# Stick-breaking cumulative sum on shared rounded-ones constants, and sparse-attention rotary half-swap moved from matmul to on-chip DMA with the head loop split in two

A Trainium2 kernel in Tile, reviewed for correctness before it was run.

## The reference

~~~python
import math
import jax
import jax.numpy as jnp
from jax import lax
import numpy as np
D_MODEL = 1024
BATCH = 1
SEQ = 256
DEPTH = 4
CHUNK = 64
N_MIXERS = 3
HEAD_DIM = 64
N_HEADS = D_MODEL // HEAD_DIM
D_FF = -(-8 * D_MODEL // (3 * 256)) * 256
RMS_EPS = 1e-6
ROPE_THETA = 10000.0
RW_DECAY_LORA = max(32, int(round(1.8 * D_MODEL ** 0.5 / 32)) * 32)
RW_AAA_LORA = max(32, int(round(1.8 * D_MODEL ** 0.5 / 32)) * 32)
RW_MV_LORA = max(32, int(round(1.3 * D_MODEL ** 0.5 / 32)) * 32)
RW_GATE_LORA = max(32, int(round(0.6 * D_MODEL ** 0.8 / 32)) * 32)
RW_GN_EPS = HEAD_DIM * 1e-5
SB_QBLOCK = 128
DS_TOPK_MAX = 256
DS_IDX_HEADS = 8
DS_IDX_DIM = 64
DS_QBLOCK = CHUNK
DS_IN_WIDTH = 3 * D_MODEL + DS_IDX_HEADS * DS_IDX_DIM + DS_IDX_DIM + DS_IDX_HEADS
N_RWKV = (DEPTH + 2) // 3
N_SB = (DEPTH + 1) // 3
N_DSA = DEPTH // 3
kernel_name = 'hybrid_rwkv7_stickbreak_dsa'
def rms_norm(x, g):
    xf = x.astype(jnp.float32)
    y = xf * lax.rsqrt(jnp.mean(xf * xf, axis=-1, keepdims=True) + RMS_EPS)
    return (y * g.astype(jnp.float32)).astype(x.dtype)
def rope(x, pos):
    half = x.shape[-1] // 2
    inv = 1.0 / (ROPE_THETA ** (jnp.arange(half, dtype=jnp.float32) / half))
    ang = pos.astype(jnp.float32)[:, None] * inv[None, :]
    cos = jnp.cos(ang)[None, :, None, :]
    sin = jnp.sin(ang)[None, :, None, :]
    xf = x.astype(jnp.float32)
    x1, x2 = xf[..., :half], xf[..., half:]
    return jnp.concatenate([x1 * cos - x2 * sin, x1 * sin + x2 * cos], axis=-1).astype(x.dtype)
def swiglu(h, w_gu, w_down):
    g, u = jnp.split(h @ w_gu, 2, axis=-1)
    return (jax.nn.silu(g) * u) @ w_down
def rwkv7_time_mix(h, v_first, mix, w_rkv, w0, w1, w2, a0, a1, a2, g1, g2, k_k, k_a, r_k, ln_w, ln_b, w_out, v_res):
    B, S, D = h.shape
    f32 = jnp.float32
    shifted = jnp.pad(h, ((0, 0), (1, 0), (0, 0)))[:, :-1]
    xm = h[:, :, None, :] + (shifted - h)[:, :, None, :] * mix
    rkv = jnp.einsum('bsjd,jde->bsje', xm[:, :, :3], w_rkv)
    r, k, v = rkv[:, :, 0], rkv[:, :, 1], rkv[:, :, 2]
    xv, xw, xa, xg = xm[:, :, 2], xm[:, :, 3], xm[:, :, 4], xm[:, :, 5]
    logw = -jax.nn.softplus(-(w0 + jnp.tanh(xw @ w1) @ w2).astype(f32)) - 0.5
    decay = jnp.exp(-jnp.exp(logw))
    a = jax.nn.sigmoid((a0 + (xa @ a1) @ a2).astype(f32))
    g = jax.nn.sigmoid(xg @ g1) @ g2
    v_layer = v
    if v_res is not None:
        v0, v1, v2 = v_res
        v = v + (v_first - v) * jax.nn.sigmoid(v0 + (xv @ v1) @ v2)
    def heads(t):
        return t.astype(f32).reshape(B, S, N_HEADS, HEAD_DIM)
    kk = heads(k * k_k)
    kk = kk * lax.rsqrt(jnp.maximum(jnp.sum(kk * kk, axis=-1, keepdims=True), 1e-24))
    k = k.astype(f32) * (1.0 + (a - 1.0) * k_a)
    rh, kh, vh, wh, ah = heads(r), heads(k), heads(v), heads(decay), heads(a)
    def step(state, inp):
        r_t, w_t, k_t, v_t, kk_t, a_t = inp
        sa = jnp.einsum('bhvk,bhk->bhv', state, kk_t)
        state = (state * w_t[:, :, None, :]
                 - sa[..., None] * (kk_t * a_t)[:, :, None, :]
                 + v_t[..., None] * k_t[:, :, None, :])
        return state, jnp.einsum('bhvk,bhk->bhv', state, r_t)
    def tmaj(t):
        return jnp.moveaxis(t, 1, 0)
    s0 = jnp.zeros((B, N_HEADS, HEAD_DIM, HEAD_DIM), f32)
    _, y = lax.scan(step, s0, (tmaj(rh), tmaj(wh), tmaj(kh), tmaj(vh), tmaj(kk), tmaj(ah)))
    y = jnp.moveaxis(y, 0, 1)
    mu = jnp.mean(y, axis=-1, keepdims=True)
    var = jnp.mean(jnp.square(y - mu), axis=-1, keepdims=True)
    y = ((y - mu) * lax.rsqrt(var + RW_GN_EPS)).reshape(B, S, D) * ln_w + ln_b
    y = y + (jnp.sum(rh * kh * r_k, axis=-1, keepdims=True) * vh).reshape(B, S, D)
    out = (y * g).astype(h.dtype) @ w_out
    return out, v_layer
def stick_breaking_attention(h, w_qkv, w_out):
    B, S, D = h.shape
    f32 = jnp.float32
    qkv = (h @ w_qkv).reshape(B, S, 3, N_HEADS, HEAD_DIM)
    q = qkv[:, :, 0].astype(f32) * HEAD_DIM ** -0.5
    k = qkv[:, :, 1].astype(f32)
    v = qkv[:, :, 2]
    nb = S // SB_QBLOCK
    q_blocks = jnp.moveaxis(q.reshape(B, nb, SB_QBLOCK, N_HEADS, HEAD_DIM), 1, 0)
    kpos = jnp.arange(S)
    def block(args):
        q_b, i = args
        qpos = i * SB_QBLOCK + jnp.arange(SB_QBLOCK)
        earlier = kpos[None, :] < qpos[:, None]
        z = jnp.einsum('bqhd,bshd->bhqs', q_b, k)
        log_1m = jnp.where(earlier, jax.nn.log_sigmoid(-z), 0.0)
        between = lax.cumsum(log_1m, axis=3, reverse=True) - log_1m
        att = jnp.where(earlier, jnp.exp(jax.nn.log_sigmoid(z) + between), 0.0)
        return jnp.einsum('bhqs,bshd->bqhd', att.astype(v.dtype), v)
    o = lax.map(block, (q_blocks, jnp.arange(nb)))
    o = jnp.moveaxis(o, 0, 1).reshape(B, S, D)
    return o @ w_out
def dsa_attention(h, w_in, q_norm, k_norm, w_out):
    B, S, D = h.shape
    f32 = jnp.float32
    pos = jnp.arange(S)
    c3 = 3 * D
    c4 = c3 + DS_IDX_HEADS * DS_IDX_DIM
    c5 = c4 + DS_IDX_DIM
    q, k, v, qi, ki, wi = jnp.split(h @ w_in, [D, 2 * D, c3, c4, c5], axis=-1)
    q = rope(rms_norm(q.reshape(B, S, N_HEADS, HEAD_DIM), q_norm), pos)
    k = rope(rms_norm(k.reshape(B, S, N_HEADS, HEAD_DIM), k_norm), pos)
    v = v.reshape(B, S, N_HEADS, HEAD_DIM)
    qi = rope(qi.reshape(B, S, DS_IDX_HEADS, DS_IDX_DIM), pos)
    ki = rope(ki.reshape(B, S, 1, DS_IDX_DIM), pos)[:, :, 0]
    wi = wi * (DS_IDX_HEADS ** -0.5 * DS_IDX_DIM ** -0.5)
    n_sel = min(DS_TOPK_MAX, S // 4)
    nb = S // DS_QBLOCK
    def blocks(t):
        return jnp.moveaxis(t.reshape(B, nb, DS_QBLOCK, *t.shape[2:]), 1, 0)
    kpos = jnp.arange(S)
    def block(args):
        q_b, qi_b, wi_b, i = args
        qpos = i * DS_QBLOCK + jnp.arange(DS_QBLOCK)
        visible = kpos[None, :] < ((qpos // CHUNK + 1) * CHUNK)[:, None]
        idx = jnp.einsum('bqhd,bsd->bqhs', qi_b, ki)
        score = jnp.einsum('bqh,bqhs->bqs', wi_b, jax.nn.relu(idx)).astype(f32)
        score = jnp.where(visible[None], score, -jnp.inf)
        top_val, top_idx = lax.top_k(score, n_sel)
        valid = top_val > -jnp.inf
        k_sel = jax.vmap(lambda kb, ib: kb[ib])(k, top_idx)
        v_sel = jax.vmap(lambda vb, ib: vb[ib])(v, top_idx)
        logits = jnp.einsum('bqhd,bqkhd->bhqk', q_b, k_sel).astype(f32) * HEAD_DIM ** -0.5
        logits = jnp.where(valid[:, None], logits, -jnp.inf)
        p = jax.nn.softmax(logits, axis=-1)
        return jnp.einsum('bhqk,bqkhd->bqhd', p.astype(v.dtype), v_sel)
    o = lax.map(block, (blocks(q), blocks(qi), blocks(wi), jnp.arange(nb)))
    o = jnp.moveaxis(o, 0, 1).reshape(B, S, D)
    return o @ w_out
def setup_inputs(seed: int = 0) -> dict:
    key = jax.random.key(seed)
    ks = iter(jax.random.split(key, 64))
    D, F, H, dh = D_MODEL, D_FF, N_HEADS, HEAD_DIM
    nA, nB, nC = N_RWKV, N_SB, N_DSA
    out_scale = D ** -0.5 / math.sqrt(2 * DEPTH)
    def nrm(shape, scale):
        return jax.random.normal(next(ks), shape, jnp.float32) * scale
    def unif(shape, lo, hi):
        return jax.random.uniform(next(ks), shape, jnp.float32, lo, hi)
    return {
        'x': nrm((BATCH, SEQ, D), 1.0),
        'norm_mix': 1.0 + nrm((DEPTH, D), 0.02),
        'norm_ffn': 1.0 + nrm((DEPTH, D), 0.02),
        'ffn_w_gu': nrm((DEPTH, D, 2 * F), D ** -0.5),
        'ffn_w_down': nrm((DEPTH, F, D), F ** -0.5 / math.sqrt(2 * DEPTH)),
        'rw_mix': unif((nA, 6, D), 0.0, 1.0),
        'rw_w_rkv': nrm((nA, 3, D, D), D ** -0.5),
        'rw_w0': unif((nA, D), -5.0, 1.0),
        'rw_w1': nrm((nA, D, RW_DECAY_LORA), D ** -0.5),
        'rw_w2': nrm((nA, RW_DECAY_LORA, D), 0.1 * RW_DECAY_LORA ** -0.5),
        'rw_a0': nrm((nA, D), 0.1),
        'rw_a1': nrm((nA, D, RW_AAA_LORA), D ** -0.5),
        'rw_a2': nrm((nA, RW_AAA_LORA, D), 0.3 * RW_AAA_LORA ** -0.5),
        'rw_g1': nrm((nA, D, RW_GATE_LORA), D ** -0.5),
        'rw_g2': nrm((nA, RW_GATE_LORA, D), RW_GATE_LORA ** -0.5),
        'rw_v0': 1.0 + nrm((nA - 1, D), 0.1),
        'rw_v1': nrm((nA - 1, D, RW_MV_LORA), D ** -0.5),
        'rw_v2': nrm((nA - 1, RW_MV_LORA, D), 0.3 * RW_MV_LORA ** -0.5),
        'rw_k_k': 0.85 + nrm((nA, D), 0.05),
        'rw_k_a': 1.0 + nrm((nA, D), 0.05),
        'rw_r_k': nrm((nA, H, dh), 0.1),
        'rw_ln_w': 1.0 + nrm((nA, D), 0.02),
        'rw_ln_b': nrm((nA, D), 0.02),
        'rw_w_out': nrm((nA, D, D), out_scale),
        'sb_w_qkv': nrm((nB, D, 3 * D), D ** -0.5),
        'sb_w_out': nrm((nB, D, D), out_scale),
        'ds_w_in': nrm((nC, D, DS_IN_WIDTH), D ** -0.5),
        'ds_q_norm': 1.0 + nrm((nC, dh), 0.02),
        'ds_k_norm': 1.0 + nrm((nC, dh), 0.02),
        'ds_w_out': nrm((nC, D, D), out_scale),
    }
def reference(x, norm_mix, norm_ffn, ffn_w_gu, ffn_w_down,
              rw_mix, rw_w_rkv, rw_w0, rw_w1, rw_w2, rw_a0, rw_a1, rw_a2, rw_g1, rw_g2,
              rw_v0, rw_v1, rw_v2, rw_k_k, rw_k_a, rw_r_k, rw_ln_w, rw_ln_b, rw_w_out,
              sb_w_qkv, sb_w_out,
              ds_w_in, ds_q_norm, ds_k_norm, ds_w_out):
    v_first = None
    for i in range(DEPTH):
        kind, j = i % N_MIXERS, i // N_MIXERS
        h = rms_norm(x, norm_mix[i])
        if kind == 0:
            v_res = None if j == 0 else (rw_v0[j - 1], rw_v1[j - 1], rw_v2[j - 1])
            y, v_layer = rwkv7_time_mix(h, v_first, rw_mix[j], rw_w_rkv[j], rw_w0[j], rw_w1[j], rw_w2[j],
                                        rw_a0[j], rw_a1[j], rw_a2[j], rw_g1[j], rw_g2[j],
                                        rw_k_k[j], rw_k_a[j], rw_r_k[j], rw_ln_w[j], rw_ln_b[j],
                                        rw_w_out[j], v_res)
            if j == 0:
                v_first = v_layer
        elif kind == 1:
            y = stick_breaking_attention(h, sb_w_qkv[j], sb_w_out[j])
        else:
            y = dsa_attention(h, ds_w_in[j], ds_q_norm[j], ds_k_norm[j], ds_w_out[j])
        x = x + y
        x = x + swiglu(rms_norm(x, norm_ffn[i]), ffn_w_gu[i], ffn_w_down[i])
    return x
_drawn_inputs = setup_inputs
def setup_inputs(seed=0):
    import zlib
    import numpy as np
    out = dict(_drawn_inputs(seed))
    spreads = {}
    factors = {'norm_mix': 3.384,
     'norm_ffn': 4.234,
     'rw_w1': 8.0,
     'rw_w2': 8.0,
     'rw_a0': 3.801,
     'rw_v0': 8.0,
     'rw_v1': 3.921,
     'rw_v2': 3.88,
     'rw_k_k': 5.866,
     'rw_k_a': 3.534,
     'rw_ln_w': 7.889,
     'rw_ln_b': 8.0,
     'ds_q_norm': 8.0,
     'ds_k_norm': 8.0}
    for name, (base, spread) in spreads.items():
        noise = np.random.default_rng([zlib.crc32(name.encode()), seed]).standard_normal(out[name].shape)
        drawn = base * np.exp(spread * noise) if base else spread * noise
        out[name] = jnp.asarray(drawn.astype(out[name].dtype))
    for name, factor in factors.items():
        out[name] = (out[name] * factor).astype(out[name].dtype)
    return out
~~~

## The kernel before

This version passed the check below.

Parts that the change does not touch are left out, as marked.

~~~python
import collections
import heapq
import math
import random
from contextlib import ExitStack
import numpy as np
import concourse.bass as bass
import concourse.tile as tile
from concourse import mybir
from concourse._compat import with_exitstack
F32 = mybir.dt.float32
F32R = mybir.dt.float32r
BF16 = mybir.dt.bfloat16
AF = mybir.ActivationFunctionType
ALU = mybir.AluOpType
AX = mybir.AxisListType
PSUM = bass.MemoryType.PSUM
DRAM = bass.MemoryType.DRAM
P = 128
S = 256
D = 1024
NC = D // P
NF = 11
C = 64
NCH = S // C
HD = 64
NIDX = 8
NSEL = 64
GRAN = 2048
PIECE = 1024
RAWS = 3
TS = 8
XMS = 4
NEG = -1.0e30
TINY_SS = 1e-24
DECAY = -math.exp(-0.5)
VECS = (
    [f"nm{i}" for i in range(4)]
    + [f"nf{i}" for i in range(4)]
    + [f"{n}{j}" for j in range(2) for n in ("mr", "mk", "mv", "mw", "ma", "mg", "w0", "a0", "kk", "ka", "rk", "lw", "lb")]
    + ["v0", "qn", "kn"]
)
VIDX = {n: i for i, n in enumerate(VECS)}
CONSTS = [("ident", 128), ("bones", 128), ("center", 128), ("twice", 128), ("mstrict", 64), ("mincl", 64),
          ("ntri", 128), ("nones", 128), ("msb", 128),
          ("rot", 128), ("dupi", 128), ("dupr", 128), ("cos", 256), ("sin", 256)]
COFF = {}
_o = 0
for _n, _w in CONSTS:
    COFF[_n] = (_o, _w)
    _o += _w
NCONST = _o
CSPLIT = [0, COFF["ntri"][0], COFF["rot"][0], NCONST]
class Region:
    def __init__(self, p0, p1, cols, width):
        self.p0, self.p1 = p0, p1
        cols = np.asarray(cols).ravel()
        self.lo, self.hi = int(cols.min()), int(cols.max()) + 1
        self.mask = None
        if len(cols) < self.hi - self.lo or len(np.unique(cols)) < self.hi - self.lo:
            self.mask = np.zeros(width, bool)
            self.mask[cols] = True
    def meets(self, o):
        if self.p0 >= o.p1 or o.p0 >= self.p1 or self.lo >= o.hi or o.lo >= self.hi:
            return False
        if self.mask is None and o.mask is None:
            return True
        lo, hi = max(self.lo, o.lo), min(self.hi, o.hi)
        a = True if self.mask is None else self.mask[lo:hi]
        b = True if o.mask is None else o.mask[lo:hi]
        return bool(np.any(a & b))
    def covers(self, o):
        return self.mask is None and self.p0 <= o.p0 and self.p1 >= o.p1 and self.lo <= o.lo and self.hi >= o.hi
class Buf:
# ... lines 75 to 81 left out
    def get(self):
        if self.real is None:
            kw = {} if self.slot is None else {"tag": self.slot, "bufs": 1}
            self.real = self.pool.tile(self.shape, self.dtype, name=self.name, **kw)
        return self.real
class View:
# ... lines 88 to 92 left out
    def __getitem__(self, idx):
        if not isinstance(idx, tuple):
            idx = (idx,)
        step = ("get", idx)
        if self.buf.kind == "dram":
            return self._with(step)
        a, b, _ = idx[0].indices(self.p1 - self.p0)
        return self._with(step, self.p0 + a, self.p0 + b, self.cols[idx[1:]])
    def rearrange(self, pattern, **sizes):
# ... lines 102 to 104 left out
        def parse(text):
            side, group = [], None
            for tok in text.replace("(", " ( ").replace(")", " ) ").split():
                if tok == "(":
                    group = []
# ... lines 110 to 115 left out
            return side
        left, right = map(parse, pattern.split("->"))
        dims = []
        for g, n in zip(left[1:], self.cols.shape):
            known = int(np.prod([sizes.get(t, 1) for t in g]))
            dims += [(t, sizes.get(t, n // known if len(g) > 1 else n)) for t in g]
        names = [t for t, _ in dims]
        c = self.cols.reshape([n for _, n in dims])
# ... lines 124 to 130 left out
    def real(self):
        ap = self.buf.get()
        for step, *args in self.steps:
            if step == "get":
                ap = ap[args[0]]
            elif step == "rearrange":
# ... lines 137 to 147 left out
class Op:
    def __init__(self, eng):
        self.eng, self.instrs, self.cost, self.table, self.cols = eng, [], 0.0, None, 0.0
        self.preds, self.succs, self.alts, self.warmer, self.parts, self.lead = set(), [], {}, False, False, None
        self.end, self.bufs, self.ns, self.lag, self.haste = 0.0, [], 0.0, 0.0, 0.0
class Queue:
    def __init__(self, plan, name):
        self.plan, self.name = plan, name
    def __getattr__(self, method):
        return lambda *args, **kw: self.plan.record(self.name, method, args, kw)
TABLES = {AF.Ln: "natural_log_exp_and_others", AF.Exp: "natural_log_exp_and_others", AF.Sigmoid: "sigmoid_and_others",
          AF.Tanh: "sigmoid_and_others", AF.Silu: "silu_and_others"}
ALTS = {("any", "copy"): [("scalar", "copy"), ("vector", "tensor_copy")],
        ("any", "tensor_tensor"): [("vector", "tensor_tensor")],
        ("any", "memset"): [("gpsimd", "memset"), ("vector", "memset")]}
FORMS = {
    "affine": {"scalar": lambda o, x, s, b: ("activation", (o, x, AF.Identity), {"scale": s, "bias": b}),
               "vector": lambda o, x, s, b: ("tensor_scalar", (o, x, s, b), {"op0": ALU.mult, "op1": ALU.add})},
    "square": {"scalar": lambda o, x: ("activation", (o, x, AF.Square), {}),
               "vector": lambda o, x: ("tensor_tensor", (o, x, x), {"op": ALU.mult})},
    "scale": {"scalar": lambda o, x, s: ("activation", (o, x, AF.Copy), {"scale": s}),
              "vector": lambda o, x, s: ("tensor_scalar", (o, x, s, None), {"op0": ALU.mult})},
    "over": {"scalar": lambda o, x, e, t: ("activation", (o, x, AF.Relu), {"bias": t}),
             "vector": lambda o, x, e, t: ("tensor_scalar", (o, x, e, 0.0), {"op0": ALU.subtract, "op1": ALU.max})}}
WINDOW, BUSY = 3413.0, 3300.0
WARMERS = 2
ROW = 3
GAP = 1100.0
RESERVES = (1, 2, 3, 4, 5, 6)
FORWARD, ROUNDS = 12, 30
SLACK, HASTE = 700.0, 10000.0
GAPS = (0.0, 1e3, 2e3, 5e3, 1e4, 3e4, 1e5)
SEEDS, SIGMA = (), 400.0
WAIT = {"tensor": 85.0, "vector": 55.0, "scalar": 40.0, "gpsimd": 40.0, "sync": 0.0}
FREE = ("raw", "xm")
FIRST = ("xb_0", "wh_0", "wh_1", "wh_2", "wl_0", "wl_1", "wl_2", "QC_0", "SZ_0", "PR_0", "s0_0", "s1_0", "SA_0")
LINE = 128
LEAD = {"xb_0": 32, "wh_0": 0, "SZ_0": 32}
BIAS = {"vector": 2.0}
ALPHA, MARGIN = 4.0, 2000.0
SWITCH = 95.0
STICK = 1000.0
FULL, PART, TINY, TRANS = 218.0, 81.0, 30.0, 109.0
LATENCY = {"tensor": 200, "scalar": 130, "vector": 130, "gpsimd": 110, "sync": 2000}
# ... lines 192 to 231 left out
class Plan:
# ... lines 233 to 240 left out
    def unit(self, at_once=1, ns=0.0):
        plan = self
        class Unit:
            def __enter__(self):
                plan.unit_op = Op("tensor")
                plan.unit_op.ns = ns
            def __exit__(self, *_):
                op, plan.unit_op = plan.unit_op, None
                op.cost /= at_once
                op.cost = op.ns or op.cost
                plan._add(op)
        return Unit()
    def _add(self, op):
# ... lines 254 to 256 left out
    def record(self, eng, method, args, kw):
# ... lines 258 to 263 left out
        else:
            alts = [(e, m, args, kw) for e, m in ALTS.get((eng, method), [(eng, method)])]
        if any(v.buf.kind == "psum" for v in views):
            alts = [a for a in alts if a[0] != "gpsimd"]
# ... lines 268 to 676 left out
    def emit(self, nc, counts, warmer):
# ... lines 678 to 681 left out
        for tag in FIRST:
            b = next(b for b in sorted((b for b in self.bufs if b.slot == tag and b.ops), key=lambda b: min(o.start for o in b.ops)))
            pad = (LEAD.get(tag, at % LINE) - at) % LINE
            if pad:
                b.pool.tile([P, pad // 4], F32, name=f"lead_{tag}")
# ... lines 687 to 697 left out
def trunk(ctx: ExitStack, tc: tile.TileContext, xT_in, vecs_in, wts, lora_in, consts_in, id32_in, outT, order, layers=None):
    nc = tc.nc
    ctx.enter_context(tc.manual_schedule())
    sb = ctx.enter_context(tc.tile_pool(name="sb", bufs=1))
    psum = ctx.enter_context(tc.tile_pool(name="psum", bufs=1, space=PSUM))
    dram = ctx.enter_context(tc.tile_pool(name="dram", bufs=1, space=DRAM))
# ... lines 704 to 707 left out
    def T(shape, group=None, name="t", dtype=F32):
        return plan.tile(sb, [P] + list(shape), dtype, group, name)
# ... lines 710 to 713 left out
    def bank(name, group="ps"):
        return plan.tile(psum, [P, 512], F32, group, name, "psum")
# ... lines 716 to 729 left out
    def consts0():
        load_consts(0)
        pool.tensor_copy(identb, cst("ident"))
        anye.copy(bonesr, cst("bones"))
    def cst(name):
        o, w = COFF[name]
        k = max(i for i in range(3) if CSPLIT[i] <= o)
# ... lines 737 to 771 left out
    def mm3(out, w, x, start, stop):
# ... lines 773 to 775 left out
        pe.matmul(out, wl, xh, start=False, stop=stop)
    def split(h, l, src):
        anye.copy(h, src)
        dve.tensor_tensor(l, src, f(h), op=ALU.subtract)
    def exact(out, w, x, hl):
        split(hl[0], hl[1], x)
        with unit():
            pe.matmul(out, w, hl[0], start=True, stop=False)
            pe.matmul(out, w, hl[1], start=False, stop=True)
    def v3(t, n):
        return t.rearrange("p (k m) -> p k m", k=n)
    def ab(t):
        return t.rearrange("p (a b) -> p a b", a=2)
    def flat(t):
        return t.rearrange("p a b -> p (a b)")
    def add2(t, o, eng=anye):
# ... lines 792 to 826 left out
    def prep_chunk(j, gname, want_xg):
# ... lines 828 to 841 left out
        else:
# ... lines 843 to 852 left out
            if j >= 2:
                for i in range(2):
                    pe.matmul(nstate["ss"][:, :S], ones, (nstate["acc"] if j == 2 else sq)[:, i],
                              start=(j == 2 and i == 0), stop=(j == 3 and i == 1))
    def rsqrt_of(ss, w, name, scale, bias):
        m, a, r = t1(name + "m")[:, :w], t1(name + "a")[:, :w], t1(name)[:, :w]
        act.activation(a, ss, AF.Ln, bias=bias, scale=scale)
# ... lines 860 to 940 left out
    def rwkv(j, layer, after):
# ... lines 942 to 1013 left out
        EF = T([2, NC, S], "xb", "EF")
# ... lines 1015 to 1061 left out
        PR = T([NC, NCH, 2, C], "PR", "PR")
        for p in range(0, NC, 2):
            L = t2("L")
# ... lines 1065 to 1076 left out
        QC = T([NC, NCH, 3, C], "QC", "QC")
# ... lines 1078 to 1099 left out
        SB = [T([2, NCH, 4, 2, C], g, "SB") for g in ("SA", "SZ")]
# ... lines 1101 to 1112 left out
        E = T([32, 32], "wh", "E")
# ... lines 1114 to 1118 left out
        A, XI = inv[:, 0], inv[:, 1]
# ... lines 1120 to 1128 left out
        XT = T([32, C], "s0", "XT")
# ... lines 1130 to 1147 left out
        lg1 = T([2 * S], "sqa", "lg1")
        sp.dma_start(lg1, lora_in[j][:, 5120:5120 + 2 * S])
        def second(out, p, r0, stop):
            r = slice(r0 + (p % 2) * 32, r0 + (p % 2) * 32 + 32)
            pe.matmul(out, lg1[r, (p // 2) * P:(p // 2 + 1) * P], sgb[r], start=(r0 > 0), stop=stop)
        for n in range(4):
            vp = product(("rv", j, n), xv, "vp")
            vps = ab(vp)
            Vn = vfirst[n]
            if j == 0:
                anye.copy(Vn, vps)
                continue
            pv_ = bank("pv"), bank("pv")
# ... lines 1161 to 1164 left out
            for i in range(2):
                act.activation(sv[:, i], pv_[i][:, :S], AF.Sigmoid, bias=vec("v0", 2 * n + i))
            dve.tensor_tensor(d_, Vn, vps, op=ALU.subtract)
            dve.tensor_tensor(d_, d_, sv, op=ALU.mult)
            dve.tensor_tensor(Vn, d_, vps, op=ALU.add)
        for p in range(0, NC, 2):
# ... lines 1171 to 1176 left out
            for hh in range(2):
                anye.copy(pairs(QC, p)[:, :, hh], c8(o[hh]))
        UVt = T([2, NC, NCH, C], "xb", "UV")
        UV = [UVt[:, hh] for hh in range(2)]
        BV = QC[:, :, :, 2, :]
        for p in range(0, NC, 2):
            if p % 4 == 0:
                o = bank("vtok"), bank("vtok")
                with unit(1, 990.0):
                    for n in range(2):
                        for c in range(NCH):
                            for q in range(2):
                                for hh, r, rb in halves:
                                    pe.matmul(o[q][r if q else rb, n * S + c * C:n * S + (c + 1) * C],
                                              vfirst[p // 2 + n][r, q, c * C:(c + 1) * C], cst("center")[r, hh * 64:hh * 64 + 64],
                                              start=True, stop=True)
                for q in range(2):
                    for hh, r, rb in halves:
                        anye.copy(UV[hh][rb, p + q:p + q + 3:2], o[q][rb, :].rearrange("p (n c t) -> p n c t", n=2, c=NCH))
            o = bank("bv")
            with unit(1, 980.0):
                for q in range(2):
                    for c in range(NCH):
                        for hh, r, rb in halves:
                            pe.matmul(o[r, q * S + c * C:q * S + (c + 1) * C], SB[p // 4][rb, hh, c, p % 4 + q, 0, :],
                                      UV[hh][rb, p + q, c, :], start=True, stop=True)
            anye.copy(pairs(BV, p), c8(o))
        for p in range(0, NC, 2):
            prs = t2("prs")
            for q in range(2):
                anye.scale(prs[:, q], pr[:, p + q], vec(f"rk{j}", p + q))
            bn = bank("bn")
            exact(bn, bonesr, flat(prs), [flat(t2("prhl", F32R)) for _ in range(2)])
            dve.tensor_tensor(pr[:, p:p + 2], ab(bn), vfirst[p // 2], op=ALU.mult)
        gT = T([NC, S], "s7", "gT")
        for p in range(0, NC, 2):
# ... lines 1213 to 1218 left out
            for i in range(2):
                anye.copy(gT[:, p + i, :], pg[i][:, :S])
        def combine(k, c0):
            X, xr_, x = XT[:, 16 * k + 4 * c0:16 * k + 4 * c0 + 8], xw[:, 16 * k + 4 * c0:16 * k + 4 * c0 + 8], xd[:, 16 * k + 4 * c0:16 * k + 4 * c0 + 8]
# ... lines 1223 to 1229 left out
            for hi in (32, 96):
                anye.copy(zs[hi:hi + 32], z[hi:hi + 32, :S])
            with unit(1, 540.0):
                for c in range(2 * NCH):
# ... lines 1234 to 1237 left out
            for lo in (0, 64):
                anye.scale(X[lo:lo + 32, :, 32:], z2[lo:lo + 32, :S].rearrange("p (c t) -> p c t", c=2 * NCH), -1.0)
        class Chain:
            def __init__(self, p0):
                self.p0, self.Sp = p0, None
                self.Y = [bank("Y", "ps" if p0 >= 4 else "g") for i in range(2)]
            def step(self, c):
# ... lines 1245 to 1247 left out
                else:
# ... lines 1249 to 1256 left out
                    for q in range(2):
                        dve.tensor_tensor(u0[:, q::2], ab(a[q][:, :2 * C]), BV[:, p0 + q:p0 + 4:2, c], op=ALU.add)
                    with unit(1, 514.0):
                        for q in range(4):
# ... lines 1261 to 1269 left out
                for hh, r, rb in halves:
                    anye.scale(UV[hh][r, p0:p0 + 4, c, :], v3(a[r, :4 * C], 4), -1.0)
                if c < NCH - 1:
                    a = bank("qu")
# ... lines 1274 to 1292 left out
        def post1(p, Y, yhl):
            sq = t1("ysq")
            act.activation(sq, Y, AF.Square)
            vb = bank("vb")
            pe.matmul(vb[:, :S], cst("bones"), sq, start=True, stop=True)
            sd = t1("ysd")
            act.activation(sd, vb[:, :S], AF.Ln, bias=eps_gn, scale=1.0 / HD)
            act.activation(sd, sd, AF.Exp, scale=-0.5)
            dve.tensor_tensor(sd, Y, sd, op=ALU.mult)
            anye.affine(sd, sd, vec(f"lw{j}", p), vec(f"lb{j}", p))
            anye.tensor_tensor(sd, sd, pr[:, p], op=ALU.add)
            anye.tensor_tensor(sd, sd, gT[:, p], op=ALU.mult)
            split(yhl[:, 0, p % 4, :], yhl[:, 1, p % 4, :], sd)
        def post(p, Y, yhl):
            sq = t2("ysq")
            act.activation(flat(sq), Y, AF.Square)
            vb = bank("vb")
            pe.matmul(vb, cst("bones"), flat(sq), start=True, stop=True)
            sd = t2("ysd")
            act.activation(flat(sd), vb, AF.Ln, bias=eps_gn, scale=1.0 / HD)
            act.activation(sd, sd, AF.Exp, scale=-0.5)
            dve.tensor_tensor(sd, ab(Y), sd, op=ALU.mult)
            for q in range(2):
                anye.affine(sd[:, q], sd[:, q], vec(f"lw{j}", p + q), vec(f"lb{j}", p + q))
            anye.tensor_tensor(sd, sd, pr[:, p:p + 2], op=ALU.add)
            anye.tensor_tensor(sd, sd, gT[:, p:p + 2], op=ALU.mult)
            split(yhl[:, 0, p % 4:p % 4 + 2, :], yhl[:, 1, p % 4:p % 4 + 2, :], sd)
        for k in range(2):
            for c in range(0, NCH, 2):
                combine(k, c)
        for half in range(2):
# ... lines 1324 to 1327 left out
            for q in range(0, 4, 2):
# ... lines 1329 to 1331 left out
                else:
                    post(4 * half + q, ch.Y[q // 2], yhl)
            out_half(("ro", j), half, lambda k: (yhl[:, 0, k, :], yhl[:, 1, k, :]), after)
    W3 = S + P
    def v_gemm(vt_, key, xs, rsc, k):
        o = [bank("vps", "g") for tb in range(2)]
# ... lines 1338 to 1341 left out
            with unit():
                for tb in range(2):
                    tsl = slice(tb * P, (tb + 1) * P)
                    pe.matmul(o[tb], xh[:, tsl], wh[:, c % 2, :], start=(c == 0), stop=False)
                    pe.matmul(o[tb], xh[:, tsl], wl[:, c % 2, :], start=False, stop=False)
                    pe.matmul(o[tb], xl[:, tsl], wh[:, c % 2, :], start=False, stop=(c == NC - 1))
        for tb in range(2):
            anye.scale(vt_[:, k, tb, :], o[tb], rsc[:, tb:tb + 1])
    def pv(o, v, vcol, ats):
        with unit(2):
            for tb in range(2):
                for hh in range(2):
                    pe.matmul(o[hh * 64:hh * 64 + 64, tb * P:S], v[:, tb, vcol + hh * 64:vcol + hh * 64 + 64],
                              ats[hh][:, tb * S:S + tb * P], start=(tb == 0), stop=(tb == 1))
    def stick(layer, after):
        xs, x = xg_of(), nstate["xg"]
        sbt, sbu = T([4096], "SA", "sbt"), T([4096], "SZ", "sbu")
        load_consts(1, sbu[:, 3072:3072 + CSPLIT[2] - CSPLIT[1]])
        msb, ntri = T([P], "kc0", "msb", BF16), T([P], "kc1", "ntri", F32R)
        pool.tensor_copy(msb, cst("msb"))
        anye.copy(ntri, cst("ntri"))
        ohl = [T([2, 4, S], f"s{h}", "ohl", F32R) for h in range(2)]
        qk_, es_ = T([8, 2, S], "QC", "qk"), T([5, 2, W3], "PR", "e")
        vt_ = sbu[:, :2048].rearrange("p (a b s) -> p a b s", a=2, b=2)
        ats_ = sbt[:, :8 * W3].rearrange("p (a b h w) -> p a b h w", a=2, b=2, h=2)
        ehl_ = [T([2, 2, W3], f"s{6 + i}", "ehl", F32R) for i in range(2)]
        rs = rsc = rq = None
        for p in range(8):
            q, k = qk_[:, p, 0], qk_[:, p, 1]
            add2(q, gemm1(("sq", p), x, "qk"))
            add2(k, gemm1(("sk", p), x, "qk"))
            if p == 0:
                rs = rstd_bcast()
                rsc = rstd_col(rs)
                rq = t1("rq")
                anye.scale(rq, rs, HD ** -0.5)
            dve.tensor_tensor(q, q, rq, op=ALU.mult)
            dve.tensor_tensor(k, k, rs, op=ALU.mult)
            for n in {0: [0], 4: [1]}.get(p, ()):
                v_gemm(vt_, ("sv", n), xs, rsc, n)
            zs = bank("z"), bank("z")
            with unit(1, 1000.0):
                for tb in range(2):
                    for hh in range(2):
                        r = slice(hh * 64, hh * 64 + 64)
                        pe.matmul(zs[hh][:, tb * S:S + tb * P], k[r, tb * P:(tb + 1) * P], q[r, tb * P:],
                                  start=(tb == 0), stop=False)
                for z in zs:
                    pe.matmul(z[:, :P], identb, msb, start=False, stop=False)
                    pe.matmul(z[:, S:W3], identb, msb, start=False, stop=True)
            at = ats_[:, p % 2, (p // 2) % 2]
            for hh in range(2):
                z, e, eh, el = zs[hh], es_[:, p % 5, hh], ehl_[p % 2][:, hh, 0], ehl_[p % 2][:, hh, 1]
                act.activation(e, z[:, :W3], AF.Abs)
                act.activation(e, e, AF.Exp, scale=-1.0)
                act.activation(e, e, AF.Ln, bias=1.0)
                dve.scalar_tensor_tensor(e, z[:, :W3], 0.0, e, op0=ALU.max, op1=ALU.add)
                split(eh, el, e)
                with unit():
                    pe.matmul(z[:, :W3], ntri, eh, start=False, stop=False, skip_group_check=True)
                    pe.matmul(z[:, :W3], ntri, el, start=False, stop=False, skip_group_check=True)
                    pe.matmul(z[:, P:S], cst("nones"), e[:, S:], start=False, stop=True, skip_group_check=True)
                act.activation(at[:, hh], z[:, :W3], AF.Exp)
            o = bank("attn_o")
            pv(o, vt_[:, p // 4], (p % 4) * P, [at[:, hh] for hh in range(2)])
            oh = ohl[p // 4]
            split(oh[:, 0, p % 4, :], oh[:, 1, p % 4, :], o[:, :S])
        out_half(("so", 0), 0, lambda k: (ohl[0][:, 0, k, :], ohl[0][:, 1, k, :]), after)
        out_half(("so", 0), 1, lambda k: (ohl[1][:, 0, k, :], ohl[1][:, 1, k, :]), after)
    def dsa(layer, after):
        xs = xg_of()
        sbt, sbu = T([4096], "SA", "sbt"), T([4096], "SZ", "sbu")
        load_consts(2, sbt[:, 3072:3072 + CSPLIT[3] - CSPLIT[2]])
        cosb = cst("cos")[:, None, :].to_broadcast([P, 2, S])
        sinb = cst("sin")[:, None, :].to_broadcast([P, 2, S])
        cols = (slice(0, P), slice(P, W3))
        ohl = [T([2, 4, S], f"s{h}", "ohl", F32R) for h in range(2)]
        qa_, qk_ = T([8, 2, S], "QC", "qa"), T([8, 2, S], "PR", "qk")
        vt_ = sbu[:, :2048].rearrange("p (a b s) -> p a b s", a=2, b=2)
        prs_ = T([5, W3], "s6", "prs")
        qi_, sqs = [sbt[:, o:o + n * 512].rearrange("p (a b s) -> p a b s", a=n, b=2) for o, n in ((0, 2), (1024, 4))]
        w_ = v3(sbu[:, 2048:2048 + 5 * W3], 5)
        hl_ = T([2, 2, 2, S], "s7", "rhl", F32R)
        rotr = T([P], "kc1", "rotr", F32R)
        anye.copy(rotr, cst("rot"))
        ips = [gemm2(("di", 0), xs, "qi")]
        rs = rstd_bcast()
        rsc = rstd_col(rs)
        rsb = rs[:, None, :].to_broadcast([P, 2, S])
        ips.append(gemm2(("di", 1), xs, "qi"))
        wh, wl = [v3(t, 8) for t in piece(("dk",))]
        o = bank("kiwi")
        for c in range(0, NC, 2):
            with unit():
                for i in range(c, c + 2):
                    mm3(o[:, :S], (wh[:, i, :], wl[:, i, :]), xs(i), start=(i == 0), stop=(i == NC - 1))
        kw = t1("kw")
        dve.tensor_tensor(kw, o[:, :S], rs, op=ALU.mult)
        def flat2(t):
            return [flat(t[:, i]) for i in range(2)]
        def rope(b, a, name, hl):
            ro = bank(name)
            if hl is None:
                pe.matmul(ro, cst("rot"), flat(a), start=True, stop=True)
            else:
                exact(ro, rotr, flat(a), flat2(hl))
            anye.tensor_tensor(b, a, cosb, op=ALU.mult)
            dve.tensor_tensor(a, ab(ro), sinb, op=ALU.mult)
            dve.tensor_tensor(b, b, a, op=ALU.add)
        for n in range(2):
            a = sqs[:, n]
            dve.tensor_tensor(a, ab(ips[n]), rsb, op=ALU.mult)
            rope(qi_[:, n], a, "rot", hl_[:, n])
        k1, k2 = bank("ki1"), bank("ki2")
        pe.matmul(k1[:, :S], cst("dupi")[:64], kw[:64], start=True, stop=True)
        pe.matmul(k2[:, :S], cst("dupr")[:64], kw[:64], start=True, stop=True)
        wps = bank("wi")
        with unit():
            for tb in range(2):
                pe.matmul(wps[:, tb * NIDX:(tb + 1) * NIDX], kw[64:72, tb * P:(tb + 1) * P], cst("ident")[64:72, 64:72],
                          start=True, stop=True)
        ki, kt = t1("ki"), t1("kt")
        dve.tensor_tensor(ki, k1[:, :S], cst("cos"), op=ALU.mult)
        dve.tensor_tensor(kt, k2[:, :S], cst("sin"), op=ALU.mult)
        dve.tensor_tensor(ki, ki, kt, op=ALU.add)
        wi = t1("wi")[:, :2 * NIDX]
        act.activation(wi, wps[:, :2 * NIDX], AF.Copy, scale=NIDX ** -0.5 * 64 ** -0.5)
        wi = ab(wi)
        sc = w_[:, 0]
        for hI in range(NIDX):
            if hI % 2 == 0:
                os = bank("idx"), bank("idx")
                with unit(2, 740.0):
                    for tb in range(2):
                        for hh in range(2):
                            r = slice(hh * 64, hh * 64 + 64)
                            pe.matmul(os[hh][:, cols[tb]], qi_[r, hI // 4, (hI // 2) % 2, tb * P:(tb + 1) * P],
                                      ki[r, :P * (tb + 1)], start=True, stop=True)
            o = os[hI % 2]
            re = w_[:, 1 + hI % 4]
            act.activation(re, o[:, :W3], AF.Relu)
            for tb in range(2):
                if hI == 0:
                    dve.tensor_scalar(sc[:, cols[tb]], re[:, cols[tb]], wi[:, tb, hI:hI + 1], None, op0=ALU.mult)
                else:
                    dve.scalar_tensor_tensor(sc[:, cols[tb]], re[:, cols[tb]], wi[:, tb, hI:hI + 1], sc[:, cols[tb]],
                                             op0=ALU.mult, op1=ALU.add)
        anye.memset(sc[:64, 64:128], -3.0e38)
        anye.memset(sc[:64, P + 192:], -3.0e38)
        m8 = t1("m8")
        for r in range(NSEL // 8):
            for tb in range(2):
                s_, m = sc[:, cols[tb]], m8[:, tb * 8:(tb + 1) * 8]
                dve.max(m, s_)
                dve.match_replace(s_, m, s_, -3.3e38)
        mk = T([W3], "sq", "mk", BF16)
        dve.tensor_scalar(mk, sc, -3.2e38, NEG, op0=ALU.is_gt, op1=ALU.mult)
        for p in range(8):
            o = gemm2(("dqk", p), xs, "qk")
            a, b = qa_[:, p], qk_[:, p]
            dve.tensor_tensor(a, ab(o), rsb, op=ALU.mult)
            for n in {0: [0], 2: [1]}.get(p, ()):
                v_gemm(vt_, ("dv", n), xs, rsc, n)
            sq = sqs[:, 2 + p % 2]
            act.activation(flat(sq), flat(a), AF.Square)
            ss = bank("qss")
            pe.matmul(ss, cst("bones"), flat(sq), start=True, stop=True)
            act.activation(flat(sq), ss, AF.Ln, bias=eps_rms, scale=1.0 / HD)
            act.activation(flat(sq), flat(sq), AF.Exp, scale=-0.5)
            for i, n in enumerate(("qn", "kn")):
                dve.scalar_tensor_tensor(a[:, i, :], a[:, i, :], vec(n, 0), sq[:, i, :], op0=ALU.mult, op1=ALU.mult)
            rope(b, a, "qrot", None)
            v = vt_[:, p // 4]
            pts, zs = [], (bank("z"), bank("z"))
            with unit(1, 1000.0):
                for tb in range(2):
                    for hh in range(2):
                        r = slice(hh * 64, hh * 64 + 64)
                        pe.matmul(zs[hh][:, cols[tb]], b[r, 0, tb * P:(tb + 1) * P], b[r, 1, :P * (tb + 1)],
                                  start=(tb == 0), stop=False)
                for z in zs:
                    pe.matmul(z[:, :W3], identb, mk, start=False, stop=True)
            for hh in range(2):
                z = zs[hh]
                nb = t1("nb")[:, :2]
                for tb in range(2):
                    dve.tensor_reduce(nb[:, tb:tb + 1], z[:, cols[tb]], axis=AX.X, op=ALU.max)
                anye.scale(nb, nb, -HD ** -0.5)
                pr, sm = prs_[:, (2 * p + hh) % 5], t1("sm")[:, :2]
                for tb in range(2):
                    act.activation(pr[:, cols[tb]], z[:, cols[tb]], AF.Exp, bias=nb[:, tb:tb + 1], scale=HD ** -0.5,
                                   accum_out=sm[:, tb:tb + 1])
                dve.reciprocal(sm, sm)
                for tb in range(2):
                    anye.scale(pr[:, cols[tb]], pr[:, cols[tb]], sm[:, tb:tb + 1])
                t = bank("pT")
                with unit():
                    for k in range(3):
                        pe.transpose(t[:, k * P:(k + 1) * P], pr[:, k * P:(k + 1) * P], cst("ident"))
                pt = w_[:, 1 + (2 * p + hh) % 4]
                anye.copy(pt, t[:, :W3])
                pts.append(pt)
            o = bank("attn_o")
            pv(o, v, (p % 4) * P, pts)
            oh = ohl[p // 4]
            split(oh[:, 0, p % 4, :], oh[:, 1, p % 4, :], o[:, :S])
        out_half(("do", 0), 0, lambda k: (ohl[0][:, 0, k, :], ohl[0][:, 1, k, :]), after)
        out_half(("do", 0), 1, lambda k: (ohl[1][:, 0, k, :], ohl[1][:, 1, k, :]), after)
    subs = _subs(layers)
    def prep_for(s):
        if s is None:
            return lambda j: sp.dma_start(outT[:, 2 * j:2 * j + 2, :], xt[j])
        kind, i = s
        return lambda j: prep_chunk(j, f"nf{i}" if kind == "ffn" else f"nm{i}", kind != "rwkv")
# ... lines 1556 to 1558 left out
    for k, (kind, i) in enumerate(subs):
        plan.stage = k
        after = prep_for(subs[k + 1] if k + 1 < len(subs) else None)
        if kind == "rwkv":
# ... lines 1563 to 1565 left out
    wx = sb.tile([P, S], BF16, name="warm_x")
    nc.vector.memset(wx, 1.0)
    wo = psum.tile([P, 512], F32, name="warm_o")
    plan.emit(nc, {"ps": 5, "g": 2, "xm": XMS, "raw": RAWS, "wh": 3, "wl": 3, "t": TS, "t2": 5},
              lambda: [nc.tensor.matmul(wo[:, :S], wx[:, :P], wx, start=True, stop=True) for _ in range(WARMERS)])
def _rows(w, r0, nr, c0, n):
    return w[r0:r0 + nr * P, c0:c0 + n].reshape(nr, P, n).transpose(1, 0, 2).reshape(P, nr * n)
def _pad(a, w, rows=P):
    out = np.zeros((rows, w), np.float32)
    out[:a.shape[0], :a.shape[1]] = a
    return out
def _piece(d, key):
# ... lines 1578 to 1587 left out
    if k in ("rr", "rk", "rv"):
        _, j, n, h = key
        return _rows(d["rw_w_rkv"][j, ("rr", "rk", "rv").index(k)], 512 * h, 4, 256 * n, 256)
    if k in ("ro", "so", "do"):
        w = d["rw_w_out"][key[1]] if k == "ro" else d["sb_w_out" if k == "so" else "ds_w_out"][0]
        return _rows(w, 512 * key[2], 4, 256 * key[3], 256)
    w = d["sb_w_qkv" if k[0] == "s" else "ds_w_in"][0]
# ... lines 1595 to 1616 left out
def _lora(d, j):
    w1, w2, a1, a2 = (d[k][j] for k in ("rw_w1", "rw_w2", "rw_a1", "rw_a2"))
    g1, g2, v1, v2 = d["rw_g1"][j], d["rw_g2"][j], d["rw_v1"][0], d["rw_v2"][0]
    last = np.zeros((4, 32, PIECE), np.float32)
    for k, w in enumerate((g2[128:], v2)):
        for i in range(2):
# ... lines 1623 to 1626 left out
NLORA = 1024 * 6
def _vectors(d):
    def ch(v):
        return np.asarray(v).reshape(NC, P).T
    v = {}
    for i in range(4):
        v[f"nm{i}"] = ch(d["norm_mix"][i])
        v[f"nf{i}"] = ch(d["norm_ffn"][i])
    for j in range(2):
        for n, k in enumerate(("mr", "mk", "mv", "mw", "ma", "mg")):
            v[f"{k}{j}"] = ch(d["rw_mix"][j, n])
        for k, n in (("w0", "rw_w0"), ("a0", "rw_a0"), ("kk", "rw_k_k"), ("ka", "rw_k_a"), ("rk", "rw_r_k"),
                     ("lw", "rw_ln_w"), ("lb", "rw_ln_b")):
            v[f"{k}{j}"] = ch(d[n][j])
    v["v0"] = ch(d["rw_v0"][0])
    for k, n in (("qn", "ds_q_norm"), ("kn", "ds_k_norm")):
        v[k] = np.repeat(np.tile(d[n][0], 2)[:, None], NC, 1)
    return np.ascontiguousarray(np.stack([v[n] for n in VECS], 1))
def _constants():
    i = np.arange(P)
    blk = (i[:, None] // 64 == i[None, :] // 64).astype(np.float32)
    c = {"ident": np.eye(P), "bones": blk, "center": np.eye(P) - blk / 64.0,
         "ntri": -(i[:, None] >= i[None, :]).astype(np.float32), "nones": -np.ones((P, P))}
    rot = np.zeros((P, P))
    for m in range(P):
        if m % 64 < 32:
            rot[m + 32, m] = -1.0
        else:
            rot[m - 32, m] = 1.0
    c["rot"] = rot
    dupi, dupr = np.zeros((P, P)), np.zeros((P, P))
    for m in range(P):
        dupi[m % 64, m] = 1.0
        dupr[:64, m] = rot[:64, m % 64]
    c["dupi"], c["dupr"] = dupi, dupr
    half = HD // 2
    inv = (1.0 / (np.float32(10000.0) ** (np.arange(half, dtype=np.float32) / np.float32(half)))).astype(np.float32)
    ang = (np.arange(S, dtype=np.float32)[:, None] * inv[None, :]).astype(np.float32)
    c["cos"] = np.cos(ang).astype(np.float32).T[i % 32]
    c["sin"] = np.sin(ang).astype(np.float32).T[i % 32]
    c["twice"] = (i[:, None] % 32 == i[None, :] % 32) & (i[:, None] // 64 == i[None, :] // 64)
    t = np.arange(C)
    c["mstrict"] = (i[:, None] % 64 < t[None, :])
    c["mincl"] = (i[:, None] % 64 <= t[None, :])
    c["msb"] = np.where(i[:, None] >= i[None, :], NEG, 0.0)
    return np.ascontiguousarray(np.concatenate([np.asarray(c[n], np.float32) for n, _ in CONSTS], 1))
_ARGS = ("xT", "vecs", "wts", "lora", "consts", "id32")
def _build(nc, layers=None):
    shapes = {"xT": (P, NC, S), "vecs": (P, len(VECS), NC), "wts": (_npieces(layers), P, PIECE), "lora": (2, P, NLORA),
              "consts": (P, NCONST), "id32": (P, 32, 32)}
    args = [nc.dram_tensor(f"in_{n}_dram", shapes[n], F32, kind="ExternalInput").ap() for n in _ARGS]
    args.append(nc.dram_tensor("out_0_dram", (P, NC, S), F32, kind="ExternalOutput").ap())
    order = []
    with tile.TileContext(nc) as tc:
        trunk(tc, *args, order, layers=layers)
    assert len(order) == shapes["wts"][0]
    return order
def _arrays(d, order):
    x = np.asarray(d["x"])[0]
    a = {
# ... lines 1687 to 1690 left out
        "consts": _constants(),
        "id32": np.ascontiguousarray(np.broadcast_to(np.eye(32, dtype=np.float32), (P, 32, 32))),
    }
    return {f"in_{n}_dram": a[n] for n in _ARGS}
# ... lines 1695 to 1704 left out
~~~

## The change

The change takes work off TensorE in the two attention layers. In the stick-breaking layer the minus sign moves into the high and low parts of `e`, so a positive triangle and an existing ones matrix replace two negative constants, and the full fp32 `nones` product becomes two float32r products. In the sparse layer the rotary sign moves into the sine table, so the half-rotation is a pure swap of 32-partition blocks done by four SBUF-to-SBUF DMAs into the freed `hl_` buffer. The head loop is split so that all q/k preparation precedes the attention heads, with the value projection at the end of the first loop and a raised priority on the mask.

~~~diff
--- before.py
+++ after.py
@@ -41,17 +41,17 @@
     + ["v0", "qn", "kn"]
 )
 VIDX = {n: i for i, n in enumerate(VECS)}
 CONSTS = [("ident", 128), ("bones", 128), ("center", 128), ("twice", 128), ("mstrict", 64), ("mincl", 64),
-          ("ntri", 128), ("nones", 128), ("msb", 128),
+          ("tri", 128), ("msb", 128),
           ("rot", 128), ("dupi", 128), ("dupr", 128), ("cos", 256), ("sin", 256)]
 COFF = {}
 _o = 0
 for _n, _w in CONSTS:
     COFF[_n] = (_o, _w)
     _o += _w
 NCONST = _o
-CSPLIT = [0, COFF["ntri"][0], COFF["rot"][0], NCONST]
+CSPLIT = [0, COFF["tri"][0], COFF["rot"][0], NCONST]
 class Region:
     def __init__(self, p0, p1, cols, width):
         self.p0, self.p1 = p0, p1
         cols = np.asarray(cols).ravel()
@@ -1356,11 +1356,11 @@
     def stick(layer, after):
         xs, x = xg_of(), nstate["xg"]
         sbt, sbu = T([4096], "SA", "sbt"), T([4096], "SZ", "sbu")
         load_consts(1, sbu[:, 3072:3072 + CSPLIT[2] - CSPLIT[1]])
-        msb, ntri = T([P], "kc0", "msb", BF16), T([P], "kc1", "ntri", F32R)
+        msb, tri = T([P], "kc0", "msb", BF16), T([P], "kc1", "tri", F32R)
         pool.tensor_copy(msb, cst("msb"))
-        anye.copy(ntri, cst("ntri"))
+        anye.copy(tri, cst("tri"))
         ohl = [T([2, 4, S], f"s{h}", "ohl", F32R) for h in range(2)]
         qk_, es_ = T([8, 2, S], "QC", "qk"), T([5, 2, W3], "PR", "e")
         vt_ = sbu[:, :2048].rearrange("p (a b s) -> p a b s", a=2, b=2)
         ats_ = sbt[:, :8 * W3].rearrange("p (a b h w) -> p a b h w", a=2, b=2, h=2)
@@ -1395,13 +1395,15 @@
                 act.activation(e, z[:, :W3], AF.Abs)
                 act.activation(e, e, AF.Exp, scale=-1.0)
                 act.activation(e, e, AF.Ln, bias=1.0)
                 dve.scalar_tensor_tensor(e, z[:, :W3], 0.0, e, op0=ALU.max, op1=ALU.add)
-                split(eh, el, e)
+                anye.scale(eh, e, -1.0)
+                dve.scalar_tensor_tensor(el, e, -1.0, f(eh), op0=ALU.mult, op1=ALU.subtract)
                 with unit():
-                    pe.matmul(z[:, :W3], ntri, eh, start=False, stop=False, skip_group_check=True)
-                    pe.matmul(z[:, :W3], ntri, el, start=False, stop=False, skip_group_check=True)
-                    pe.matmul(z[:, P:S], cst("nones"), e[:, S:], start=False, stop=True, skip_group_check=True)
+                    pe.matmul(z[:, :W3], tri, eh, start=False, stop=False, skip_group_check=True)
+                    pe.matmul(z[:, :W3], tri, el, start=False, stop=False, skip_group_check=True)
+                    pe.matmul(z[:, P:S], onesr, eh[:, S:], start=False, stop=False, skip_group_check=True)
+                    pe.matmul(z[:, P:S], onesr, el[:, S:], start=False, stop=True, skip_group_check=True)
                 act.activation(at[:, hh], z[:, :W3], AF.Exp)
             o = bank("attn_o")
             pv(o, vt_[:, p // 4], (p % 4) * P, [at[:, hh] for hh in range(2)])
             oh = ohl[p // 4]
@@ -1438,21 +1440,23 @@
         kw = t1("kw")
         dve.tensor_tensor(kw, o[:, :S], rs, op=ALU.mult)
         def flat2(t):
             return [flat(t[:, i]) for i in range(2)]
-        def rope(b, a, name, hl):
-            ro = bank(name)
+        def rope(b, a, ro, hl):
             if hl is None:
-                pe.matmul(ro, cst("rot"), flat(a), start=True, stop=True)
+                for i in range(4):
+                    sp.dma_start(ro[32 * i:32 * i + 32], a[32 * (i ^ 1):32 * (i ^ 1) + 32])
+                    plan.ops[-1].cost, plan.ops[-1].lag = 250.0, 1000.0
             else:
                 exact(ro, rotr, flat(a), flat2(hl))
+                ro = ab(ro)
             anye.tensor_tensor(b, a, cosb, op=ALU.mult)
-            dve.tensor_tensor(a, ab(ro), sinb, op=ALU.mult)
+            dve.tensor_tensor(a, ro, sinb, op=ALU.mult)
             dve.tensor_tensor(b, b, a, op=ALU.add)
         for n in range(2):
             a = sqs[:, n]
             dve.tensor_tensor(a, ab(ips[n]), rsb, op=ALU.mult)
-            rope(qi_[:, n], a, "rot", hl_[:, n])
+            rope(qi_[:, n], a, bank("rot"), hl_[:, n])
         k1, k2 = bank("ki1"), bank("ki2")
         pe.matmul(k1[:, :S], cst("dupi")[:64], kw[:64], start=True, stop=True)
         pe.matmul(k2[:, :S], cst("dupr")[:64], kw[:64], start=True, stop=True)
         wps = bank("wi")
@@ -1495,13 +1499,14 @@
                 dve.max(m, s_)
                 dve.match_replace(s_, m, s_, -3.3e38)
         mk = T([W3], "sq", "mk", BF16)
         dve.tensor_scalar(mk, sc, -3.2e38, NEG, op0=ALU.is_gt, op1=ALU.mult)
+        plan.ops[-1].haste = 30000
         for p in range(8):
             o = gemm2(("dqk", p), xs, "qk")
             a, b = qa_[:, p], qk_[:, p]
             dve.tensor_tensor(a, ab(o), rsb, op=ALU.mult)
-            for n in {0: [0], 2: [1]}.get(p, ()):
+            for n in {7: [0, 1]}.get(p, ()):
                 v_gemm(vt_, ("dv", n), xs, rsc, n)
             sq = sqs[:, 2 + p % 2]
             act.activation(flat(sq), flat(a), AF.Square)
             ss = bank("qss")
@@ -1509,9 +1514,11 @@
             act.activation(flat(sq), ss, AF.Ln, bias=eps_rms, scale=1.0 / HD)
             act.activation(flat(sq), flat(sq), AF.Exp, scale=-0.5)
             for i, n in enumerate(("qn", "kn")):
                 dve.scalar_tensor_tensor(a[:, i, :], a[:, i, :], vec(n, 0), sq[:, i, :], op0=ALU.mult, op1=ALU.mult)
-            rope(b, a, "qrot", None)
+            rope(b, a, hl_[:, p % 4 // 2, p % 2].bitcast(F32), None)
+        for p in range(8):
+            b = qk_[:, p]
             v = vt_[:, p // 4]
             pts, zs = [], (bank("z"), bank("z"))
             with unit(1, 1000.0):
                 for tb in range(2):
@@ -1645,15 +1652,12 @@
 def _constants():
     i = np.arange(P)
     blk = (i[:, None] // 64 == i[None, :] // 64).astype(np.float32)
     c = {"ident": np.eye(P), "bones": blk, "center": np.eye(P) - blk / 64.0,
-         "ntri": -(i[:, None] >= i[None, :]).astype(np.float32), "nones": -np.ones((P, P))}
+         "tri": (i[:, None] >= i[None, :]).astype(np.float32)}
     rot = np.zeros((P, P))
     for m in range(P):
-        if m % 64 < 32:
-            rot[m + 32, m] = -1.0
-        else:
-            rot[m - 32, m] = 1.0
+        rot[m ^ 32, m] = 1.0
     c["rot"] = rot
     dupi, dupr = np.zeros((P, P)), np.zeros((P, P))
     for m in range(P):
         dupi[m % 64, m] = 1.0
@@ -1662,9 +1666,9 @@
     half = HD // 2
     inv = (1.0 / (np.float32(10000.0) ** (np.arange(half, dtype=np.float32) / np.float32(half)))).astype(np.float32)
     ang = (np.arange(S, dtype=np.float32)[:, None] * inv[None, :]).astype(np.float32)
     c["cos"] = np.cos(ang).astype(np.float32).T[i % 32]
-    c["sin"] = np.sin(ang).astype(np.float32).T[i % 32]
+    c["sin"] = np.sin(ang).astype(np.float32).T[i % 32] * np.where(i % 64 < 32, -1.0, 1.0)[:, None]
     c["twice"] = (i[:, None] % 32 == i[None, :] % 32) & (i[:, None] // 64 == i[None, :] // 64)
     t = np.arange(C)
     c["mstrict"] = (i[:, None] % 64 < t[None, :])
     c["mincl"] = (i[:, None] % 64 <= t[None, :])
~~~

## The check

The check is the build for the chip, then a run in the instruction-level simulator with its race detector on. The run must end, and the outputs must be finite and agree with the reference within bounds. The ways it can end:

A. it passes
B. a data race: two accesses to the same memory (SBUF, PSUM or DRAM) that nothing orders, a PSUM bank conflict among them
C. a semaphore race: a wait that different increments can meet, or an increment or clear that is not ordered with a wait and can change what the wait sees
D. deadlock or hang: instructions wait on each other for ever, whether the build finds the cycle, the simulator stops, or the run times out
E. NaN or inf turns up in an output or on the way
F. wrong values: finite, but they differ from the reference by more than the check allows
G. a read of memory that was never written or still holds another tile's data, or an access out of bounds
H. the build refuses the kernel: no space, an operand or instruction that the hardware rules do not allow, or a check of the builder such as low-precision accumulation
I. the chip stops the program with an error

## The review, before the run

**Stick-breaking algebra.** `anye.scale(eh, e, -1.0)` gives eh = round(-e). The next line gives el = (e·-1) - eh, so eh + el = -e. `tri` is the negation of `ntri`, so the triangle product is unchanged. The two `onesr` products on `eh[:, S:]` and `el[:, S:]` replace `nones @ e[:, S:]`; shapes agree (128 columns into `z[:, P:S]`). Precision matches the triangle path, which already used the split. Masked entries give e = 0, so -0 is harmless.

**PSUM flags in z.** The tb=0 matmul starts the bank and writes columns 0..255, so `z[:, P:S]` has its bits set and every later `start=False` matmul on those columns adds. The Trainium skill's PSUM page states this rule. The extra matmul only moves the stop flag to the last product.

**Constants.** CONSTS loses one 128-column entry. `CSPLIT[1]` follows `COFF["tri"]`, so the second load is 256 columns at `sbu[:, 3072:3328]`, clear of `vt_` (0..2047). Both constants are copied out to `kc0` and `kc1` before the loop.

**Rotary sign.** The old rot gave -a[m+32] for m%64<32 and a[m-32] otherwise. The new `rot[m ^ 32, m] = 1.0` gives a[m^32], and the sine rows with i%64<32 are negated. The products are equal. `dupr` is built from the same rot and `kt` uses the same signed sine, so ki agrees. The qi path still uses `exact` with `rotr`.

**DMA swap.** For i = 0..3, destination block i takes block i^1, which is m^32. Source `a` and destination `hl_[:, p % 4 // 2, p % 2]` are both [P, 2, S], giving [32, 2, 256] per DMA. Across all four, 128 partitions are written before the read. The bitcast to F32 avoids a dtype cast, which the skill's DMA page allows only from GpSimd.

**Ordering around the swap.**
- The DMAs read `a` after the two `scalar_tensor_tensor` writes.
- `dve.tensor_tensor(a, ro, sinb, ...)` overwrites `a` only after all four DMAs, because it also reads `ro`.
- Heads p and p+4 share a destination, and the later DMA waits for the earlier DVE read.
- The first writes to `hl_` wait for the PE reads by the qi `exact`.
- These are ordinary tile dependencies, and no semaphore is written by hand. The bitcast view is already relied on through `f(h)` in `split`.

**Loop split.** `qa_` and `qk_` hold all eight pairs of heads, so nothing is overwritten between the loops. `vt_` is filled at p = 7, before any `pv` in trace order. `sqs[:, 2 + p % 2]`, `prs_` and `w_` keep their rotations. `hl_` is the only `s7` tile in this layer.

**Banks and queue order.** Attention heads can be planned before v exists and hold "ps" banks while the `w_` slots wait for `pv`. The planner assigns slots in one topological order, and the old `qrot` bank is gone, so pressure falls. A rope DMA can hold up weight DMAs on the sync queue, but only along that same order.

**Doubtful places.** `onesr` is not defined in the visible lines, and it must be a float32r [128, 128] tile. The diff adds no definition, so it must already stand beside `bonesr`. `plan.ops[-1].cost`, `lag` and `haste` match fields that `Op` already has.

The place of least trust is the plain-F32 DMA write into `rhl`, a tile that float32r matmuls also read. A location-wide rounding check in the build could object. In time order, though, those matmuls read only data rounded by `split`.

A 75%, B 4%, C 1%, D 3%, E 1%, F 4%, G 2%, H 9%, I 1%
Forecast: A

## The result

The version passed the check. It also gave the right result on a Trainium2 chip.

## Why

**Signs and the stick-breaking sum.** `anye.scale(eh, e, -1.0)` makes `eh` the rounded -e. `dve.scalar_tensor_tensor(el, e, -1.0, f(eh), op0=ALU.mult, op1=ALU.subtract)` makes `el` what is left of -e. Their sum carries the sign that `ntri` and `nones` carried before. With `tri` positive, `z` receives the same negative suffix sum. A factor of +1.0 on `e` in the `el` line, or `tri` left negative, would have turned decay into growth.

**Accumulation in `z`.** The tb=0 product writes columns 0 to 255 with `start=(tb == 0)`, and the tb=1 product fills 256 to 383. By the Trainium skill's PSUM page the bits of `z[:, P:S]` are then set, so the two `onesr` products add. They replace one fp32 product by a high and a low part, the scheme the triangle products already used. Dropping the `el` product would have left a rounding error in that block. How large it would be is not run.

**Rotary signs.** Three places use the rotation: the `qi` path through `rotr`, the `ki` path through `dupr`, and the head path through DMA. `rot[m ^ 32, m] = 1.0` strips the sign for the first two, and the DMAs carry none. The factor `np.where(i % 64 < 32, -1.0, 1.0)` restores it in the sine rows that all three multiply by. Had `rot` kept its -1 entries, `qi` and `ki` would each have taken the sign twice and the index scores would have come from a wrong rotation.

**The block swap.** Block i of `ro` takes block `i ^ 1` of `a`, which is partition m ^ 32. All moves go through dim 0, 32 partitions at a time, and four trips fill all 128.

**Dtype of the destination.** `hl_` is an F32R tile and `a` is F32. The skill's DMA page says that a float32r destination always casts, and that a casting DMA must be issued from GpSimd, while these come from `sp`. The `.bitcast(F32)` in the call makes it a plain copy. Without it the build would be expected to refuse the DMA; that is not run.

**Reuse of `hl_` and `a`.** `hl_[:, p % 4 // 2, p % 2]` has four places, so heads 0 and 4, 1 and 5, and so on share one. The earlier head's `dve.tensor_tensor(a, ro, sinb, op=ALU.mult)` must read before the later head's DMAs write. The same instruction overwrites `a`, the DMA source, but it needs `ro` from all four DMAs and so follows them. The places first hold the `qi` split, whose readers are the `exact` matmuls and, for the high part, the subtraction in `split`. The run with the race detector on reported no race on these pairs; the lines that derive the order are left out.

**The split loop.** `qa_` and `qk_` have eight entries, so head 7's preparation overwrites no earlier head. `v_gemm` now runs at p = 7, before every `pv` in code order. `mk` stays in its own tile until the second loop reads it.

**Not settled.** No earlier try or run with a part left out is shown. The definition of `onesr`, the planner and its use of `cost`, `lag` and `haste` are not printed. The pass shows that they serve here. It does not show how much margin the values or the slots have.

## On a chip

The simulator run alone does not show that the chip keeps the order around the new on-chip DMAs. The chip run reported here gave the right result, which agrees with that order having held there; whether it holds in every timing is not shown.

## The review in hindsight

The forecast was right. The deciding steps were the sign bookkeeping, "The products are equal. `dupr` is built from the same rot and `kt` uses the same signed sine, so ki agrees", and the observation that the overwrite of `a` also reads `ro` and so comes after the four DMAs. The bitcast was also correctly named as what keeps the swap free of a cast.

Two supports were thinner than they sounded. "These are ordinary tile dependencies" passes over `tc.manual_schedule()` and the kernel's own `Plan`, whose regions and order also bear on the hazards. "The bitcast view is already relied on through `f(h)`" takes for granted what `f` does, which the printed code does not show. Neither changed the outcome. The stated worry, a plain F32 write into a tile that float32r matmuls read, did not come true.

## What to carry to other kernels

When a sign moves from one constant to another, list every user of both constants and check that each takes the sign exactly once. When a matmul is replaced by an on-chip DMA, check the partition blocks through dim 0, the dtype on both sides, since a float32r destination counts as a cast, and the count of destination places against the trips that reuse them. For an in-place update of the DMA's source, look for what makes it wait for the completion of every DMA that reads that source, such as a read of all their results in the same instruction.
